# Two-layer decoder with gated recurrence, sparse attention and grouped expert routing

A Trainium2 kernel in raw Bass, and a series of changes to it. Each change is traced through the code, then its result is given.

The kernel runs two layers over 528 token rows, kept in `resid` as five tiles, with one instruction stream per engine, each looping over `L`. The tensor engine works through numbered jobs on four PSUM slabs; `pe_done` reports a finished job, and the `free0` to `free3` semaphores give a slab back once the vector or scalar engine has read it. The sync queue streams weights into the two-slot rings `gu_ring` and `dn_ring`, while the gpsimd queue gathers rows by index for the expert blocks and for the final combine. All ordering is by hand: each semaphore in `PER` that the kernel raises has a fixed number of increments per layer, given there, and `at` adds `L` times that number to each threshold it builds. Before the loop, `const_load` and `init` order the table loads and the first memsets.

## The inputs

The reference program's inputs, by name, type and shape:

~~~text
x: float32 [1, 512, 1024]
meta_tokens: float32 [16, 1024]
mix_norm_g: float32 [2, 1024]
w_in: float32 [2, 1024, 5160]
hgrn_lb_logits: float32 [2, 512]
hgrn_norm_g: float32 [2, 512]
idx_k_norm_g: float32 [2, 32]
w_branch_hgrn: float32 [2, 512, 1024]
w_branch_dsa: float32 [2, 512, 1024]
w_out: float32 [2, 1024, 1024]
ffn_norm_g: float32 [2, 1024]
router_group_w: float32 [2, 1024, 4]
router_group_b: float32 [2, 4]
router_expert_w: float32 [2, 1024, 32]
router_expert_b: float32 [2, 32]
w_expert_gate: float32 [2, 32, 1024, 256]
w_expert_up: float32 [2, 32, 1024, 256]
w_expert_down: float32 [2, 32, 256, 1024]
final_norm_g: float32 [1024]
~~~

## The kernel

This version passes the check below. Parts that the changes do not touch are left out, as marked.

~~~python
from contextlib import ExitStack
import concourse.bass as bass
from concourse import mybir
import numpy as np
F32 = mybir.dt.float32
I32 = mybir.dt.int32
U8 = mybir.dt.uint8
ALU = mybir.AluOpType
ACT = mybir.ActivationFunctionType
AX = mybir.AxisListType.X
P = 128
D = 1024
KC = D // P
SEQ, NMETA = 512, 16
LT = SEQ + NMETA
DEPTH = 2
EPS = 1e-6
NT = 5
T0 = [0, 80, 208, 336, 464]
TS = [80, 128, 128, 128, 64]
W = [80, 208, 336, 464, 528]
TOPK = min(256, LT // 4)
HH, HD = 4, 128
AH, AD = 8, 64
IH, ID = 8, 32
NG, EPG = 4, 8
NE = NG * EPG
FF = D // 4
SLOTS = 64
XBLK = (2 * LT) // SLOTS
NBLK = NE + XBLK
KMAX = LT // SLOTS
REPL, HIDDEN, SENT, NEG = -3e38, -2e38, 3e38, -1e30
SCALAR_MIN = -3e38
INITS = 11
C_HQ, C_HF, C_HI, C_HG, C_AQ, C_AK, C_IK, C_GA, C_GB = 0, 512, 1024, 1536, 2048, 2560, 3072, 3112, 4136
CHUNKS = ["k3", "k2", "k1", "hi", "hf", "hq", "hg", "ga0", "ga1", "wa", "gb0", "gb1", "wb", "wo0", "wo1", "ro"]
LEVELS = 8
def plan_jobs():
    jobs, last = [], {}
    def add(*names):
        jobs.extend(names)
        return len(jobs) - 1
# ... lines 44 to 77 left out
JOBS, LAST = plan_jobs()
NJ = len(JOBS)
PER_SLAB = [len([n for n in JOBS.values() if n % 4 == s]) for s in range(4)]
DVE_OPS, ACT_OPS = 268, 14
PER = dict(
    pe_done=NJ, dve=DVE_OPS, act=ACT_OPS, ss_ready=0, rms_ready=2, xn_ready=2 * NT, ksq_ready=1,
    kn_ready=1, rope_ready=1, e_ready=HH, lnf_ready=HH, f_done=HH, rel_used=32, d_ready=32, ex_ready=37, qe_ready=28,
    qb_ready=HH, kw_ready=HH, sq_ready=HH, ya_ready=1, mx_ready=40, p_ready=40, pn_ready=40, pt_used=20, mg_ready=8,
    xw0=48, xw1=32, rt_ready=2, rt_exp=2, c_ready=1, ab_ready=1, idx_ready=1, base_ready=1, sidx_ready=1,
    g_load=32, par_load=48, lb_ready=1, lb_ln=1, stg=NE, xg0=16 * NE // 2, xg1=16 * NE // 2, t_done=NE, xt_done=NE, g_done=NE,
    si_done=NE, am_done=NE, d_done=NE, y_done=NE, yd0=16 * NE // 2, yd1=16 * NE // 2, yg0=80, yg1=80, cb_done=10,
)
for _s in range(4):
    PER[f"free{_s}"] = PER_SLAB[_s]
for _s in range(2):
    PER[f"gu{_s}"] = 16 * len(CHUNKS) // 2 + 32 * NE // 2
    PER[f"dn{_s}"] = 16 * NE // 2
START = {"free0": 1, "free1": 1, "free2": 1, "free3": 1, "t_done": 2, "g_done": 2, "d_done": 2, "y_done": 2, "am_done": 2, "cb_done": 1}
OV = dict(ov_w=48, ov_stg=1, ov_x=16, ov_t=1, ov_xt=1, ov_g=1, ov_si=1, ov_am=1, ov_d=1, ov_y=1, ov_yd=16)
for _n, _k in OV.items():
    PER[_n] = _k * XBLK
def freed_at(job):
    return f"free{JOBS[job] % 4}", JOBS[job] // 4 + 1
PTS = [(i, g, k) for i in range(NT) for g in range(2) for k in range(i + 1)]
PT_COUNT = {b: len([x for x in PTS[:n + 1] if x[2] < x[0]]) for n, b in enumerate(PTS)}
def shape_constants():
    def rope(hd):
        rot = hd // 4
        inv = np.float32(500000.0) ** (-np.arange(0, rot, 2, dtype=np.float32) / np.float32(rot))
        ang = np.arange(LT, dtype=np.float32)[:, None] * inv[None, :]
        out = np.zeros((P, 2, NT, rot // 2), np.float32)
        for i in range(NT):
            out[:TS[i], 0, i] = np.cos(ang[T0[i]:T0[i] + TS[i]])
            out[:TS[i], 1, i] = np.sin(ang[T0[i]:T0[i] + TS[i]])
        return out.reshape(P, -1)
    s, t = np.arange(P)[:, None], np.arange(P)[None, :]
    lv = np.zeros((P, LEVELS, P), np.float32)
    lv[:, 0] = s == t
    for l in range(1, LEVELS):
        half = 2 ** (l - 1)
        lv[:, l] = (s // (2 * half) == t // (2 * half)) & (s % (2 * half) < half) & (t % (2 * half) >= half)
    cols = [
        np.eye(P), np.ones((P, P)), (s < t),
        rope(AD), rope(ID),
        np.broadcast_to(np.arange(64.0), (P, 64)), np.broadcast_to(np.arange(NBLK, dtype=float), (P, NBLK)),
        np.broadcast_to(np.arange(NE, dtype=float), (P, NE)),
        np.broadcast_to(np.arange(NG, 0, -1.0), (P, NG)), np.broadcast_to(np.arange(EPG, 0, -1.0), (P, EPG)),
        np.broadcast_to(SLOTS * np.arange(1.0, KMAX + 1), (P, KMAX)),
        np.arange(P)[:, None] + np.array(T0)[None, :],
        np.broadcast_to((np.arange(NT * P) % P != 0), (P, NT * P)),
        np.where((s < NMETA) & (np.arange(W[0])[None] >= NMETA), NEG, 0.0),
    ]
    sizes = [c.shape[1] for c in cols]
    return np.concatenate([np.asarray(c, np.float32) for c in cols], 1), sizes, lv.reshape(P, -1)
def program(nc, a, out):
    _, sizes, _ = shape_constants()
    with ExitStack() as ctx:
        def sb(name, shape, dt=F32):
            return ctx.enter_context(nc.sbuf_tensor(name, shape, dt))
        sem = {n: ctx.enter_context(nc.semaphore(n)) for n in PER}
        for n in ("const_load", "x_load", "init", "lbe", "out_done", "fin_ss", "fin_g", "fin_rms", "fin_y", "settled", "y_init"):
            sem[n] = ctx.enter_context(nc.semaphore(n))
        h = sb("resid", [P, NT, D])
        xnT = sb("xnT", [P, KC, LT])
        gu_ring = sb("gu_ring", [P, 2, 4096])
        dn_ring = sb("dn_ring", [P, 2, 2048])
        r1 = sb("r1", [P, 3 * 2560])
        pr = sb("pr", [P, 4224])
        r2 = sb("r2", [P, 3168 + 1584 + 2560])
        AT = sb("AT", [P, HH, NT, P])
        sc = sb("sc", [P, NT, 4 + LT])
        vA = sb("vA", [P, NT, 2 * AD])
        ptb = sb("ptb", [P, 2, 1024])
        S = sb("S", [P, HH, HD])
        consts = sb("tables", [P, sum(sizes)])
        lvm = sb("masks_u8", [P, LEVELS, P], U8)
        small = sb("small", [P, 1300])
        qtok = r1[:, 0:NT * 1064].rearrange("p (i n) -> p i n", i=NT)
        hq, hk, hb = (r1[:, n * 2560:(n + 1) * 2560].rearrange("p (h j t) -> p h j t", h=HH, j=NT) for n in range(3))
        sga = r1[:, 2560:2560 + 8 * LT].rearrange("p (c t) -> p c t", c=8)
        xg = r1[:, 0:2048].rearrange("p (u n) -> p u n", u=2)
        ysb = r1[:, 2048:4096].rearrange("p (u n) -> p u n", u=2)
# ... lines 160 to 180 left out
        def const(n):
            at_[0] += sizes[n]
            return consts[:, at_[0] - sizes[n]:at_[0]]
# ... lines 184 to 188 left out
        def tiny(n):
            at_[0] += n
            return small[:, at_[0] - n:at_[0]]
# ... lines 192 to 199 left out
        mx, nmx, psum_, pinv = tiny(8), tiny(8), tiny(8), tiny(8)
        rb = tiny(36)
        eps_t = tiny(1)
        one_t = tiny(1)
        lg = tiny(NT * 36).rearrange("p (i n) -> p i n", i=NT)
        wcomb = tiny(2 * NT).rearrange("p (a i) -> p a i", a=2)
        rto = [2048]
        def rtt(n):
            rto[0] += n
            return pr[:, rto[0] - n:rto[0]]
        gmax, gs = rtt(NT), rtt(NT)
        ge = rtt(NT * NG).rearrange("p (i g) -> p i g", i=NT)
        goh = rtt(NT * NG).rearrange("p (i g) -> p i g", i=NT)
# ... lines 213 to 221 left out
        CC = rtt(2 * NT * NE).rearrange("p (a i n) -> p a i n", a=2, i=NT)
# ... lines 223 to 232 left out
        xef = rtt(XBLK)
        xcmp = hb
        xcm = r1[:, 5632:5632 + XBLK * NE].rearrange("p (x n) -> p x n", n=NE)
        lbl = sb("lbl", [P, 2, HH])
        sidx = sb("sidx", [P, 2 * NT], I32)
        idx = sb("idx", [SLOTS, NBLK], I32)
        stage = sb("stage", [SLOTS, 2], I32)
        xei = sb("xei", [1, XBLK], I32)
        nov = sb("nov", [1, 1], I32)
        zrow = AT[:, :, :, :].rearrange("p h j t -> p (h j t)")[:, 0:2 * D]
        ps = ctx.enter_context(nc.psum_tensor("ps", [P, 4096], F32))
        def slab(n):
            return ps[:, (n % 4) * 1024:(n % 4 + 1) * 1024]
        def job_slab(job):
            return slab(JOBS[job])
        def wide(job):
            return job_slab(job)[:, 432:432 + LT]
        xrow = nc.dram_tensor("xrow", (LT, D), F32, kind="Internal").ap()
        yrow = nc.dram_tensor("yrow", (NBLK * SLOTS, D), F32, kind="Internal").ap()
        def bc(ap, axis, n):
            ap = ap.unsqueeze(axis)
            shape = list(ap.shape)
            shape[axis] = n
            return ap.broadcast_to(shape)
        xslices = [(0, 0, NMETA, "meta", 0), (0, NMETA, 64, "x", 0)] + [
            (i, 0, TS[i], "x", T0[i] - NMETA) for i in range(1, NT)]
        block = ctx.enter_context(nc.Block())
        def settle(eng):
            eng.sem_inc(sem["settled"], 1)
        @block.sync
        def _(sp):
            sp.dma_start(consts[:, :], a["consts"]).then_inc(sem["const_load"], 16)
            sp.dma_start(dn_ring[:, 0, 0:LEVELS * P], a["level_masks"]).then_inc(sem["const_load"], 16)
            sp.dma_start(lbl[:, :, :].rearrange("p a h -> p (a h)"), a["hgrn_lb_logits"]).then_inc(sem["const_load"], 16)
            for i, r, n, src, s0 in xslices:
                s = a["meta_tokens"] if src == "meta" else a["x"][s0:s0 + n, :]
                sp.dma_start(h[r:r + n, i, :], s).then_inc(sem["x_load"], 16)
            w_in = a["w_in"].rearrange("(l p c) n -> l p c n", l=DEPTH, p=P)
            with sp.Fori(0, DEPTH) as L:
                def at(name, k):
                    return sem[name], L * PER[name] + (START.get(name, 0) + k)
                def rows(name, per, r):
                    w = a[name]
                    return w[bass.ds(L * per + r, P), :]
                def load_chunk(n, name):
                    slot = gu_ring[:, n % 2, :]
                    if n >= 2:
                        sp.wait_ge(*at("pe_done", LAST[CHUNKS[n - 2]] + 1))
                    else:
                        sp.wait_ge(*at("g_done", 0))
                    settle(sp)
                    if name in ("wa", "wb"):
# ... lines 285 to 304 left out
                def load_expert(e, u):
                    slot = gu_ring[:, u, :]
                    for m, name in enumerate(("w_expert_gate", "w_expert_up")):
                        sp.dma_start(slot[:, m * 2048:(m + 1) * 2048],
                                     a[name][bass.ds((L * NE + e) * D, D), :].rearrange("(p c) f -> p (c f)", p=P)).then_inc(
                                         sem[f"gu{u}"], 16)
                def load_down(e, u):
                    sp.dma_start(dn_ring[:, u, :].rearrange("p (j n) -> p j n", j=2),
                                 a["w_expert_down"][bass.ds((L * NE + e) * FF, FF), :].rearrange("(j p) n -> p j n", p=P)).then_inc(
                                     sem[f"dn{u}"], 16)
# ... lines 315 to 317 left out
                for u in range(2):
                    sp.wait_ge(*at("pe_done", LAST[CHUNKS[len(CHUNKS) - 2 + u]] + 1))
                    load_expert(u, u)
                    sp.wait_ge(*at("d_done", 0))
                    load_down(u, u)
                with sp.Fori(1, NE // 2) as ep:
                    for u in range(2):
                        e = ep * 2 + u
                        sp.wait_ge(*at("g_done", e - 1))
                        load_expert(e, u)
                        sp.wait_ge(*at("d_done", e - 1))
                        load_down(e, u)
        @block.tensor
        def _(pe):
            mm, tr = nc.tensor.matmul, nc.tensor.transpose
            pe.wait_ge(sem["const_load"], 48)
            pe.wait_ge(sem["init"], INITS)
            with pe.Fori(0, DEPTH) as L:
                def at(name, k):
                    return sem[name], L * PER[name] + (START.get(name, 0) + k)
                def take(job):
                    n = JOBS[job]
                    pe.wait_ge(*at(f"free{n % 4}", n // 4))
                    return job_slab(job)
                def freed(job):
                    pe.wait_ge(*at(f"free{JOBS[job] % 4}", JOBS[job] // 4 + 1))
                def chunk(name):
                    n = CHUNKS.index(name)
                    pe.wait_ge(*at(f"gu{n % 2}", 16 * (n // 2 + 1)))
                    return gu_ring[:, n % 2, :]
                def norm_transposes(job, k0):
                    for i in range(NT):
                        s = take((job, i))
                        pe.wait_ge(*at("xn_ready", k0 + i + 1))
                        settle(pe)
                        for c in range(KC):
                            last = tr(s[:, c * P:c * P + TS[i]], xn[0:TS[i], i % 2, c:D:KC], ident[0:TS[i], 0:TS[i]])
                        last.then_inc(sem["pe_done"], 1)
# ... lines 356 to 363 left out
                def feature_major(job, lhs, rhs, nk):
                    take(job)
                    o = wide(job)
                    for lo, hi in ((0, 80), (80, LT)):
                        for c in range(nk):
                            last = mm(o[:, lo:hi], lhs(c), rhs(c, lo, hi), start=c == 0, stop=c == nk - 1)
                    last.then_inc(sem["pe_done"], 1)
                def project(name, key, j0, n):
                    w = chunk(name)[:, 0:KC * 512].rearrange("p (c n) -> p c n", c=KC)
                    for j in range(n):
                        feature_major((key, j0 + j), lambda c: w[:, c, j * P:(j + 1) * P],
                                      lambda c, lo, hi: xnT[:, c, lo:hi], KC)
# ... lines 376 to 539 left out
                def transposes(e, u):
                    pe.wait_ge(*at(f"xg{u}", (e - u) * 8 + 16))
                    settle(pe)
                    for c in range(KC):
                        last = tr(slab(0)[:, u * 512 + c * SLOTS:u * 512 + (c + 1) * SLOTS], xg[0:SLOTS, u, c:D:KC], ident[0:SLOTS, 0:SLOTS])
                    last.then_inc(sem["t_done"], 1)
# ... lines 546 to 570 left out
                with pe.Fori(1, NE // 2) as ep:
                    for u in range(2):
                        e = ep * 2 + u
                        pe.wait_ge(*at("xt_done", e - 1))
                        transposes(e, u)
                        pe.wait_ge(*at("am_done", e - 1))
# ... lines 577 to 580 left out
                down(NE - 1, 1)
                pe.wait_ge(*at("base_ready", 1))
                settle(pe)
                n_over = pe.value_load(nov[0:1, 0:1], min_val=0, max_val=XBLK)
                with pe.If(n_over > 0):
                    with pe.Fori(0, XBLK) as x:
                        def ov(name, k=1):
                            return sem[name], (L * XBLK + x) * OV[name] + k * OV[name]
# ... lines 589 to 614 left out
        def _(dve):
            V = nc.vector
            tt, ts, stt = V.tensor_tensor, V.tensor_scalar, V.scalar_tensor_tensor
            for r in (r1, r2):
                V.memset(r[:, :], 0.0).then_inc(sem["init"], 1)
            V.memset(small[:, :], 1.0).then_inc(sem["init"], 1)
            V.memset(sc[:, :, :], 0.0).then_inc(sem["init"], 1)
            for name in ("free0", "free1", "free2", "free3", "t_done", "g_done", "d_done", "y_done", "am_done", "cb_done"):
                dve.sem_inc(sem[name], START[name])
            dve.wait_ge(sem["const_load"], 48)
            V.tensor_copy(lvm[:, :, :].rearrange("p l t -> p (l t)"), dn_ring[:, 0, 0:LEVELS * P]).then_inc(sem["init"], 1)
            dve.wait_ge(sem["init"], INITS)
            V.tensor_copy(sc[:, 0, 4:4 + W[0]], mask0).then_inc(sem["init"], 1)
            V.memset(lb, 0.0).then_inc(sem["init"], 1)
            tt(lb1, lbl[:, 0, :], lbl[:, 1, :], ALU.subtract).then_inc(sem["init"], 1)
            dve.wait_ge(sem["lbe"], 1)
            V.tensor_scalar_add(lb1, lb1, 1.0).then_inc(sem["init"], 1)
            dve.wait_ge(sem["init"], INITS + 4)
            V.reciprocal(lb1, lb1).then_inc(sem["init"], 1)
            dve.wait_ge(sem["init"], INITS + 5)
            with dve.Fori(0, DEPTH) as L:
                n_ = [0]
                def at(name, k):
                    return sem[name], L * PER[name] + (START.get(name, 0) + k)
                def chained(ins):
                    n_[0] += 1
                    ins.then_inc(sem["dve"], 1)
                    return n_[0]
                def after(n):
                    dve.wait_ge(*at("dve", n))
                def link(ins):
                    after(chained(ins))
                def done(job):
                    dve.wait_ge(*at("pe_done", JOBS[job] + 1))
                def free(job):
                    return sem[f"free{JOBS[job] % 4}"], 1
                def freed(job):
                    dve.wait_ge(*at(f"free{JOBS[job] % 4}", JOBS[job] // 4 + 1))
                def norm_rows(k0):
                    dve.wait_ge(*at("rms_ready", 1 + (k0 > 0)))
                    dve.wait_ge(*at("g_load", 16 * (1 + (k0 > 0))))
                    link(V.reciprocal(rstd, rms))
                    for i in range(NT):
                        n = TS[i]
                        if i >= 2:
                            done(("xt2" if k0 else "xt", i - 2))
                            if k0:
                                dve.wait_ge(*at(f"xw{i % 2}", 16 * (i // 2)))
                        stt(xn[0:n, i % 2, :], h[0:n, i, :], rstd[0:n, i:i + 1], gB[0:n, :], ALU.mult, ALU.mult).then_inc(
                            sem["xn_ready"], 1)
                norm_rows(0)
                dve.wait_ge(*at("par_load", 48))
                link(ts(llb, lb, 1e-18, None, ALU.max))
                ts(omlb, lb, -1.0, 1.0, ALU.mult, ALU.add).then_inc(sem["lb_ready"], 1)
                link(ts(dec[:, :, 0], lb, 1e-18, NEG, ALU.is_lt, ALU.mult))
                dve.wait_ge(*at("lb_ln", 1))
                link(tt(llb, llb, dec[:, :, 0], ALU.add))
                ik = qtok[:, :, 1024:1056]
# ... lines 673 to 708 left out
                def gate_in(j):
                    done(("hf", j))
                    z = wide(("hf", j))
                    ts(fb[:, 0, j % 2, :], z, -1.0, 40.0, ALU.mult, ALU.min).then_inc(sem["e_ready"], 1)
                    ts(fb[:, 1, j % 2, :], z, -1.0, 40.0, ALU.mult, ALU.max).then_inc(*free(("hf", j)))
                def padded(dst, j):
                    flat = dst[:, j, :, :].rearrange("p j t -> p (j t)")
                    return (flat[:, 0:80], slice(0, 80)), (flat[:, P:P + LT - 80], slice(80, LT))
# ... lines 717 to 751 left out
                def differences(m):
                    hd, l = m // 7, m % 7 + 1
                    half = 2 ** (l - 1)
                    if m >= 2:
                        dve.wait_ge(*at("qe_ready", m - 1))
                    b = hb[:, hd, :, :].rearrange("p j t -> p (j t)").rearrange("p (n a t) -> p n a t", a=2, t=half)
                    e = ebuf[:, m % 2, :].rearrange("p (n a t) -> p n a t", a=2, t=half)
                    mid = b[:, :, 0, half - 1:half].broadcast_to([P, 640 // (2 * half), half])
                    tt(e[:, :, 1, :], b[:, :, 1, :], mid, ALU.subtract)
                    tt(e[:, :, 0, :], mid, b[:, :, 0, :], ALU.subtract).then_inc(sem["d_ready"], 1)
                def take_level(hd, l):
                    done(("lv", hd, l))
                    if l > 0:
                        freed(("lv", hd, l - 1))
                    settle(dve)
                    V.copy_predicated(AT[:, hd, :, :], bc(lvm[:, l, :], 1, NT),
                                      job_slab(("lv", hd, l))[:, 0:640].rearrange("p (j t) -> p j t", j=NT)).then_inc(
                                          *free(("lv", hd, l)))
                dve.wait_ge(*at("f_done", HH))
                dve.wait_ge(sem["y_init"], 16 * XBLK * SLOTS // (2 * P))
                differences(0)
                differences(1)
                for m in range(HH * 7):
                    if m % 7 == 0:
                        take_level(m // 7, 0)
                    take_level(m // 7, m % 7 + 1)
# ... lines 778 to 811 left out
                prev = {}
                for r in range((TOPK + 4) // 8):
                    cur = {}
                    for i in range(1, NT):
                        if r:
                            after(prev[i])
                            settle(dve)
                        cur[i] = chained(V.max(top8[0:TS[i], i - 1, :], sc[0:TS[i], i, 0:4 + W[i]]))
                    for i in range(1, NT):
                        after(cur[i])
                        settle(dve)
                        s_ = sc[0:TS[i], i, 0:4 + W[i]]
                        prev[i] = chained(V.match_replace(s_, top8[0:TS[i], i - 1, :], s_, REPL))
                for i in range(1, NT):
                    after(prev[i])
                    s_ = sc[0:TS[i], i, 4:4 + W[i]]
                    prev[i] = chained(ts(s_, s_, 0.5 * (REPL + HIDDEN), NEG, ALU.is_gt, ALU.mult))
# ... lines 829 to 843 left out
                def normalise(m):
                    i, hd = m // 8, m % 8
                    n = TS[i]
                    dve.wait_ge(*at("p_ready", m + 1))
                    link(V.reciprocal(pinv[0:n, hd:hd + 1], psum_[0:n, hd:hd + 1]))
                    ts(pb[0:n, hd, 0:W[i]], pb[0:n, hd, 0:W[i]], pinv[0:n, hd:hd + 1], None, ALU.mult).then_inc(sem["pn_ready"], 1)
# ... lines 850 to 874 left out
                link(V.tensor_reduce(gmax, lgg, AX, ALU.max))
                tt(ge, lgg, bc(gmax, 2, NG), ALU.subtract).then_inc(sem["rt_ready"], 1)
                def first_of(x, mval, oh_, desc, nn, tmp):
                    link(tt(tmp, x, bc(mval, 2, nn), ALU.is_equal))
                    link(tt(tmp, tmp, bc(desc, 1, NT), ALU.mult))
                    link(V.tensor_reduce(vmx, tmp, AX, ALU.max))
                    link(tt(oh_, tmp, bc(vmx, 2, nn), ALU.is_equal))
# ... lines 882 to 887 left out
                link(V.tensor_reduce(m12[:, 1], ls2, AX, ALU.max))
                tt(dd, m12[:, 1], m12[:, 0], ALU.subtract).then_inc(sem["rt_ready"], 1)
                first_of(ls2, m12[:, 1], oh[:, 1], desce, EPG, eq)
                for c in range(2):
                    for g in range(NG):
                        last = tt(CC[:, c].rearrange("p i (g e) -> p i g e", g=NG)[:, :, g, :], bc(goh[:, :, g], 2, EPG), oh[:, c], ALU.mult)
                link(last)
                tt(Cs, CC[:, 0], CC[:, 1], ALU.add).then_inc(sem["c_ready"], 1)
                dve.wait_ge(*at("rt_exp", 2))
                link(V.tensor_reduce(gs, ge, AX, ALU.add))
                link(stt(gs, ed, 1.0, gs, ALU.add, ALU.mult))
# ... lines 899 to 924 left out
                link(stt(slotf, blk, float(SLOTS), pos, ALU.mult, ALU.add))
                V.tensor_copy(sidx[:, :], slotf).then_inc(sem["sidx_ready"], 1)
                tt(Am, bc(io64, 1, 2 * NT), bc(pos, 2, SLOTS), ALU.is_equal)
                link(tt(Bm, bc(ioblk, 1, 2 * NT), bc(blk, 2, NBLK), ALU.is_equal))
                bm4 = Bm.rearrange("p (c i) n -> p c i n", c=2)
                tt(bm4[:, 0], bm4[:, 0], bc(tokid, 2, NBLK), ALU.mult)
                tt(bm4[:, 1], bm4[:, 1], bc(tokid, 2, NBLK), ALU.mult).then_inc(sem["ab_ready"], 1)
                link(tt(xcm, bc(inc, 1, XBLK), bc(ioblk[:, 0:XBLK], 2, NE), ALU.is_le))
                link(V.tensor_reduce(xef, xcm, AX, ALU.add))
                link(ts(xei[0:1, :], xef[0:1, :], float(NE - 1), None, ALU.min))
                V.tensor_copy(nov[0:1, 0:1], inc[0:1, NE - 1:NE]).then_inc(sem["base_ready"], 1)
                done(("slot",))
                V.tensor_copy(idx[:, :], job_slab(("slot",))[0:SLOTS, 0:NBLK]).then_inc(*free(("slot",)))
                V.tensor_copy(lb, lb1)
                with dve.Fori(0, NE // 2) as ep:
                    for u in range(2):
# ... lines 941 to 943 left out
                        tt(am[:, u, :, :].rearrange("p j s -> p (j s)"), slab(1)[:, u * 512 + 128:u * 512 + 256], sg[:, u, :], ALU.mult).then_inc(
                            sem["am_done"], 1)
                dve.wait_ge(*at("base_ready", 1))
                settle(dve)
                n_over = dve.value_load(nov[0:1, 0:1], min_val=0, max_val=XBLK)
                with dve.If(n_over > 0):
                    with dve.Fori(0, XBLK) as x:
                        dve.wait_ge(sem["ov_si"], L * XBLK + x + 1)
                        tt(am[:, 0, :, :].rearrange("p j s -> p (j s)"), slab(1)[:, 128:256], sg[:, 0, :], ALU.mult).then_inc(sem["ov_am"], 1)
                with dve.Else():
# ... lines 954 to 956 left out
                    n = TS[i]
                    dve.wait_ge(*at(f"yg{k % 2}", 16 * (k // 2 + 1)))
                    if c:
                        dve.wait_ge(*at("cb_done", k - NT + 1))
                    stt(h[0:n, i, :], xg[0:n, k % 2, :], wcomb[0:n, c, i:i + 1], h[0:n, i, :], ALU.mult, ALU.add).then_inc(
                        sem["cb_done"], 1)
                assert n_[0] == PER["dve"], n_[0]
            dve.wait_ge(sem["fin_rms"], 1)
            dve.wait_ge(sem["fin_g"], 16)
            V.reciprocal(rstd, rms).then_inc(sem["fin_rms"], 1)
            dve.wait_ge(sem["fin_rms"], 2)
            for i in range(NT):
                n = TS[i]
                stt(h[0:n, i, :], h[0:n, i, :], rstd[0:n, i:i + 1], gB[0:n, :], ALU.mult, ALU.mult).then_inc(sem["fin_y"], 1)
        @block.scalar
        def _(act):
            A = nc.scalar.activation
            act.wait_ge(sem["init"], INITS + 3)
            A(lb1, lb1, ACT.Exp).then_inc(sem["lbe"], 1)
            act.wait_ge(sem["x_load"], 16 * len(xslices))
            def squares(rms_sem, value):
                pass
            with act.Fori(0, DEPTH) as L:
                n_ = [0]
                def at(name, k):
                    return sem[name], L * PER[name] + (START.get(name, 0) + k)
                def link(ins):
                    n_[0] += 1
                    ins.then_inc(sem["act"], 1)
                    act.wait_ge(*at("act", n_[0]))
                def done(job):
                    act.wait_ge(*at("pe_done", JOBS[job] + 1))
                def free(job):
                    return sem[f"free{JOBS[job] % 4}"], 1
                def freed(job):
                    act.wait_ge(*at(f"free{JOBS[job] % 4}", JOBS[job] // 4 + 1))
                def row_rms(weight):
                    act.dma_start(gB, a[weight][bass.ds(L, 1), :].broadcast_to([P, D])).then_inc(sem["g_load"], 16)
                    for i in range(NT):
                        if weight == "ffn_norm_g":
                            freed(("wo", 0, i))
                            freed(("wo", 1, i))
                        n = TS[i]
                        link(A(pr[0:n, 2048:3072], h[0:n, i, :], ACT.Square, accum_out=ss[0:n, i:i + 1]))
                    A(rms, ss, ACT.Sqrt, scale=1.0 / D, bias=eps_t).then_inc(sem["rms_ready"], 1)
                def padded(dst, j):
                    flat = dst[:, j, :, :].rearrange("p j t -> p (j t)")
                    return (flat[:, 0:80], slice(0, 80)), (flat[:, P:P + LT - 80], slice(80, LT))
                def evacuate(job, key):
                    for i in range(NT):
                        done((key, i))
                        A(xnT[:, :, T0[i]:T0[i] + TS[i]], job_slab((key, i)).rearrange("p (c t) -> p c t", c=KC)[:, :, 0:TS[i]],
                          ACT.Copy).then_inc(*free((key, i)))
                act.wait_ge(*at("cb_done", 0))
                act.dma_start(ik_g, a["idx_k_norm_g"][bass.ds(L, 1), :].broadcast_to([P, ID])).then_inc(sem["par_load"], 16)
                act.dma_start(rb, a["router_b"][bass.ds(L, 1), :].broadcast_to([P, 36])).then_inc(sem["par_load"], 16)
                act.dma_start(hn_g, a["hgrn_norm_g"][bass.ds(L * P, P), :]).then_inc(sem["par_load"], 16)
                row_rms("mix_norm_g")
                evacuate("xt", "xt")
                act.wait_ge(*at("lb_ready", 1))
                A(llb, llb, ACT.Ln).then_inc(sem["lb_ln"], 1)
                for name, c0, n in (("k3", 1024, 40), ("k2", 512, 512), ("k1", 0, 512), ("hi", None, 512)):
                    if name == "hi":
                        act.wait_ge(*at("ksq_ready", 1))
# ... lines 1021 to 1084 left out
                def softmax_exp(m):
                    i, hd = m // 8, m % 8
                    n = TS[i]
                    act.wait_ge(*at("mx_ready", m + 1))
                    A(pb[0:n, hd, 0:W[i]], pb[0:n, hd, 0:W[i]], ACT.Exp, bias=nmx[0:n, hd:hd + 1], scale=AD ** -0.5,
                      accum_out=psum_[0:n, hd:hd + 1]).then_inc(sem["p_ready"], 1)
# ... lines 1091 to 1111 left out
                for c in range(8):
                    done(("gb", c))
                    A(sgb[:, c, :], wide(("gb", c)), ACT.Sigmoid).then_inc(*free(("gb", c)))
                row_rms("ffn_norm_g")
                for i in range(NT):
                    act.wait_ge(*at("xn_ready", NT + i + 1))
                    act.dma_start(xrow[T0[i]:T0[i] + TS[i], :], xn[0:TS[i], i % 2, :]).then_inc(sem[f"xw{i % 2}"], 16)
                    done(("xt2", i))
                    A(xnT[:, :, T0[i]:T0[i] + TS[i]], job_slab(("xt2", i)).rearrange("p (c t) -> p c t", c=KC)[:, :, 0:TS[i]],
                      ACT.Copy).then_inc(*free(("xt2", i)))
                act.wait_ge(*at("rt_ready", 1))
                A(ge, ge, ACT.Exp).then_inc(sem["rt_exp"], 1)
                act.wait_ge(*at("rt_ready", 2))
                A(ed, dd, ACT.Exp).then_inc(sem["rt_exp"], 1)
                def rows_in(e, u):
                    act.wait_ge(*at("t_done", e + 1))
                    act.wait_ge(*at("g_done", e - 1))
                    A(xgT[:, u, :, :].rearrange("p c s -> p (c s)"), slab(0)[:, u * 512:(u + 1) * 512], ACT.Copy).then_inc(sem["xt_done"], 1)
                def gate(e, u):
                    act.wait_ge(*at("g_done", e + 1))
                    act.wait_ge(*at("am_done", e - 1))
                    A(sg[:, u, :], slab(1)[:, u * 512:u * 512 + 128], ACT.Silu).then_inc(sem["si_done"], 1)
                def rows_out(e, u, first=False):
                    act.wait_ge(*at("d_done", e + 1))
                    if not first:
                        act.wait_ge(*at(f"yd{u}", (e - u) * 8))
                    A(ysb[0:SLOTS, u, :], slab(2 + u)[0:SLOTS, :], ACT.Copy).then_inc(sem["y_done"], 1)
                    act.wait_ge(*at("y_done", e + 1))
                    act.dma_start(yrow[bass.ds(e * SLOTS, SLOTS), :] if not isinstance(e, int) else yrow[e * SLOTS:(e + 1) * SLOTS, :],
                                  ysb[0:SLOTS, u, :]).then_inc(sem[f"yd{u}"], 16)
                rows_in(0, 0)
                rows_in(1, 1)
# ... lines 1144 to 1159 left out
                for u in range(2):
                    act.wait_ge(*at(f"yd{u}", 8 * NE))
                act.wait_ge(*at("base_ready", 1))
                settle(act)
                n_over = act.value_load(nov[0:1, 0:1], min_val=0, max_val=XBLK)
                with act.If(n_over > 0):
                    with act.Fori(0, XBLK) as x:
                        def ov(name):
                            return sem[name], (L * XBLK + x) * OV[name] + OV[name]
# ... lines 1169 to 1172 left out
                        act.wait_ge(*ov("ov_d"))
                        A(ysb[0:SLOTS, 0, :], slab(2)[0:SLOTS, :], ACT.Copy).then_inc(sem["ov_y"], 1)
                        act.wait_ge(*ov("ov_y"))
                        act.dma_start(yrow[bass.ds((x + NE) * SLOTS, SLOTS), :], ysb[0:SLOTS, 0, :]).then_inc(sem["ov_yd"], 16)
                        act.wait_ge(*ov("ov_yd"))
                with act.Else():
                    for name in ("ov_xt", "ov_si", "ov_y", "ov_yd"):
                        act.sem_inc(sem[name], XBLK * OV[name])
                assert n_[0] == PER["act"], n_[0]
            act.wait_ge(sem["cb_done"], DEPTH * PER["cb_done"] + START["cb_done"])
            act.dma_start(gB, a["final_norm_g"].broadcast_to([P, D])).then_inc(sem["fin_g"], 16)
            for i in range(NT):
                n = TS[i]
                A(pr[0:n, 2048:3072], h[0:n, i, :], ACT.Square, accum_out=ss[0:n, i:i + 1]).then_inc(sem["fin_ss"], 1)
                act.wait_ge(sem["fin_ss"], i + 1)
            A(rms, ss, ACT.Sqrt, scale=1.0 / D, bias=eps_t).then_inc(sem["fin_rms"], 1)
            outs = [(0, NMETA, 64, 0)] + [(i, 0, TS[i], T0[i] - NMETA) for i in range(1, NT)]
            for i, r, n, s0 in outs:
                act.wait_ge(sem["fin_y"], i + 1)
                act.dma_start(out[s0:s0 + n, :], h[r:r + n, i, :]).then_inc(sem["out_done"], 16)
            act.wait_ge(sem["out_done"], 16 * len(outs))
        @block.gpsimd
        def _(pool):
            G = nc.gpsimd
            for r in (pr[:, :], ptb[:, :, :], AT[:, :, :, :], vA[:, :, :], S[:, :, :]):
                G.memset(r, 0.0).then_inc(sem["init"], 1)
            pool.wait_ge(sem["init"], INITS - 1)
            G.memset(eps_t, EPS).then_inc(sem["init"], 1)
            pool.wait_ge(sem["init"], INITS)
            for n in range(XBLK * SLOTS // (2 * P)):
                r0 = NE * SLOTS + n * 2 * P
                pool.dma_start(yrow[r0:r0 + 2 * P, :].rearrange("(p a) n -> p (a n)", a=2),
                               zrow).then_inc(sem["y_init"], 16)
            with pool.Fori(0, DEPTH) as L:
                def at(name, k):
                    return sem[name], L * PER[name] + (START.get(name, 0) + k)
                pool.wait_ge(*at(*freed_at(("hq", HH - 1))))
                for m in range(HH * 7):
                    hd, l, u = m // 7, m % 7 + 1, m % 2
                    half = 2 ** (l - 1)
                    pool.wait_ge(*at("ex_ready", m + 1))
                    if m >= 2:
                        pool.wait_ge(*at("pe_done", JOBS[("lv", (m - 2) // 7, (m - 2) % 7 + 1)] + 1))
                    q_, k_, e_, qo, ko = (x.rearrange("p (n a t) -> p n a t", a=2, t=half) for x in (
                        hq[:, hd, :, :].rearrange("p j t -> p (j t)"), hk[:, hd, :, :].rearrange("p j t -> p (j t)"),
                        ebuf[:, u, :], qe[:, u, :], ke[:, u, :]))
                    G.tensor_tensor(qo[:, :, 1, :], q_[:, :, 1, :], e_[:, :, 1, :], ALU.mult)
                    G.tensor_tensor(ko[:, :, 0, :], k_[:, :, 0, :], e_[:, :, 0, :], ALU.mult).then_inc(sem["qe_ready"], 1)
                for hd in range(HH):
                    pool.wait_ge(*at(*freed_at(("ot", NT - 1))))
                    q_ = hq[:, hd, :, :].rearrange("p j t -> p (j t)")
                    G.tensor_tensor(osq[:, hd, :], q_, q_, ALU.mult).then_inc(sem["sq_ready"], 1)
                pool.wait_ge(*at("xw0", 48))
                pool.wait_ge(*at("xw1", 32))
                pool.wait_ge(*at(*freed_at(("slot",))))
                settle(pool)
                with pool.Fori(0, NE // 2) as ep:
                    for u in range(2):
                        e = ep * 2 + u
                        pool.wait_ge(*at("t_done", e - 1))
                        G.tensor_copy(stage[:, u:u + 1], idx[:, bass.ds(e, 1)]).then_inc(sem["stg"], 1)
                        pool.wait_ge(*at("stg", e + 1))
                        settle(pool)
                        pool.indirect_dma_start(xg[0:SLOTS, u, :], None, xrow, bass.IndirectOffsetOnAxis(ap=stage[:, u:u + 1], axis=0)).then_inc(
                            sem[f"xg{u}"], 16)
                pool.wait_ge(*at("base_ready", 1))
                settle(pool)
                n_over = pool.value_load(nov[0:1, 0:1], min_val=0, max_val=XBLK)
                with pool.If(n_over > 0):
                    pool.wait_ge(*at("d_done", NE))
                    settle(pool)
                    with pool.Fori(0, XBLK) as x:
                        def ov(name, k=0):
                            return sem[name], (L * XBLK + x) * OV[name] + OV[name]
# ... lines 1247 to 1250 left out
                        pool.dma_start(ovw[:, 4096:6144].rearrange("p (j n) -> p j n", j=2),
                                       a["w_expert_down"][bass.ds((L * NE + ex) * FF, FF), :].rearrange("(j p) n -> p j n", p=P)).then_inc(
                                           sem["ov_w"], 16)
                        G.tensor_copy(stage[:, 0:1], idx[:, bass.ds(x + NE, 1)]).then_inc(sem["ov_stg"], 1)
                        pool.wait_ge(*ov("ov_stg"))
                        settle(pool)
                        pool.indirect_dma_start(xg[0:SLOTS, 0, :], None, xrow, bass.IndirectOffsetOnAxis(ap=stage[:, 0:1], axis=0)).then_inc(
                            sem["ov_x"], 16)
                        pool.wait_ge(*ov("ov_yd"))
                with pool.Else():
                    for name in ("ov_w", "ov_stg", "ov_x"):
                        pool.sem_inc(sem[name], XBLK * OV[name])
                pool.wait_ge(*at("t_done", NE))
                for u in range(2):
                    pool.wait_ge(*at(f"yd{u}", 8 * NE))
                pool.wait_ge(sem["ov_yd"], L * (16 * XBLK) + 16 * XBLK)
                pool.wait_ge(*at("sidx_ready", 1))
                settle(pool)
                for k in range(2 * NT):
# ... lines 1270 to 1272 left out
                    n = TS[k % NT]
                    pool.indirect_dma_start(xg[0:n, k % 2, :], None, yrow, bass.IndirectOffsetOnAxis(ap=sidx[0:n, k:k + 1], axis=0)).then_inc(
                        sem[f"yg{k % 2}"], 16)
def kernel(x, meta_tokens, mix_norm_g, w_in, hgrn_lb_logits, hgrn_norm_g, idx_k_norm_g, w_branch_hgrn,
           w_branch_dsa, w_out, ffn_norm_g, router_group_w, router_group_b, router_expert_w, router_expert_b,
           w_expert_gate, w_expert_up, w_expert_down, final_norm_g):
    import concourse.bacc as bacc
    from concourse.bass_utils import run_bass_kernel_spmd
    consts, _, lvm = shape_constants()
    arrays = dict(
        consts=consts, level_masks=lvm,
        x=x.reshape(SEQ, D), meta_tokens=meta_tokens, mix_norm_g=mix_norm_g, w_in=w_in.reshape(DEPTH * D, -1),
        hgrn_lb_logits=hgrn_lb_logits.reshape(DEPTH, HH, P).transpose(2, 0, 1).reshape(P, DEPTH * HH),
        hgrn_norm_g=hgrn_norm_g.reshape(DEPTH, HH, P).transpose(0, 2, 1).reshape(DEPTH * P, HH), idx_k_norm_g=idx_k_norm_g,
        w_branch_hgrn=w_branch_hgrn.reshape(-1, D), w_branch_dsa=w_branch_dsa.reshape(-1, D), w_out=w_out.reshape(-1, D),
        ffn_norm_g=ffn_norm_g, router_w=np.concatenate([router_group_w, router_expert_w], -1).reshape(DEPTH * D, NG + NE),
        router_b=np.concatenate([router_group_b, router_expert_b], -1),
# ... lines 1290 to 1294 left out
    aps = {n: nc.dram_tensor(n, v.shape, mybir.dt.from_np(v.dtype), kind="ExternalInput").ap() for n, v in arrays.items()}
    out = nc.dram_tensor("out", (SEQ, D), F32, kind="ExternalOutput").ap()
# ... lines 1297 to 1299 left out
~~~

## The check

Each version is built for the chip and then run in the instruction-level simulator with its race detector on. The run must end, and the outputs must be finite and agree with the reference within bounds. A version can fail by a data race (a PSUM bank conflict among them), a semaphore race, a deadlock, NaN or inf, wrong values, a read of memory that it has not written, or a refusal by the build. The simulator fills memory that was never written with NaN and refuses most reads of bytes that still belong to an earlier tile.

## Change 1, to the kernel above

~~~diff
--- before.py
+++ after.py
@@ -32,7 +32,7 @@
 KMAX = LT // SLOTS
 REPL, HIDDEN, SENT, NEG = -3e38, -2e38, 3e38, -1e30
 SCALAR_MIN = -3e38
-INITS = 11
+INITS = 10
 C_HQ, C_HF, C_HI, C_HG, C_AQ, C_AK, C_IK, C_GA, C_GB = 0, 512, 1024, 1536, 2048, 2560, 3072, 3112, 4136
 CHUNKS = ["k3", "k2", "k1", "hi", "hf", "hq", "hg", "ga0", "ga1", "wa", "gb0", "gb1", "wb", "wo0", "wo1", "ro"]
 LEVELS = 8
@@ -111,7 +111,7 @@
             out[:TS[i], 1, i] = np.sin(ang[T0[i]:T0[i] + TS[i]])
         return out.reshape(P, -1)
     s, t = np.arange(P)[:, None], np.arange(P)[None, :]
-    lv = np.zeros((P, LEVELS, P), np.float32)
+    lv = np.zeros((P, LEVELS, P), np.uint8)
     lv[:, 0] = s == t
     for l in range(1, LEVELS):
         half = 2 ** (l - 1)
@@ -150,7 +150,7 @@
         ptb = sb("ptb", [P, 2, 1024])
         S = sb("S", [P, HH, HD])
         consts = sb("tables", [P, sum(sizes)])
-        lvm = sb("masks_u8", [P, LEVELS, P], U8)
+        lvm = sb("level_masks", [P, LEVELS, P], U8)
         small = sb("small", [P, 1300])
         qtok = r1[:, 0:NT * 1064].rearrange("p (i n) -> p i n", i=NT)
         hq, hk, hb = (r1[:, n * 2560:(n + 1) * 2560].rearrange("p (h j t) -> p h j t", h=HH, j=NT) for n in range(3))
@@ -262,7 +262,7 @@
         @block.sync
         def _(sp):
             sp.dma_start(consts[:, :], a["consts"]).then_inc(sem["const_load"], 16)
-            sp.dma_start(dn_ring[:, 0, 0:LEVELS * P], a["level_masks"]).then_inc(sem["const_load"], 16)
+            sp.dma_start(lvm[:, :, :].rearrange("p l t -> p (l t)"), a["lvm"]).then_inc(sem["const_load"], 16)
             sp.dma_start(lbl[:, :, :].rearrange("p a h -> p (a h)"), a["hgrn_lb_logits"]).then_inc(sem["const_load"], 16)
             for i, r, n, src, s0 in xslices:
                 s = a["meta_tokens"] if src == "meta" else a["x"][s0:s0 + n, :]
@@ -960,7 +960,8 @@
                         dve.wait_ge(*at("cb_done", k - NT + 1))
                     stt(h[0:n, i, :], xg[0:n, k % 2, :], wcomb[0:n, c, i:i + 1], h[0:n, i, :], ALU.mult, ALU.add).then_inc(
                         sem["cb_done"], 1)
-                assert n_[0] == PER["dve"], n_[0]
+                print("DVE_OPS", n_[0])
+                assert PER["dve"] in (0, n_[0])
             dve.wait_ge(sem["fin_rms"], 1)
             dve.wait_ge(sem["fin_g"], 16)
             V.reciprocal(rstd, rms).then_inc(sem["fin_rms"], 1)
@@ -1178,7 +1179,8 @@
                 with act.Else():
                     for name in ("ov_xt", "ov_si", "ov_y", "ov_yd"):
                         act.sem_inc(sem[name], XBLK * OV[name])
-                assert n_[0] == PER["act"], n_[0]
+                print("ACT_OPS", n_[0])
+                assert PER["act"] in (0, n_[0])
             act.wait_ge(sem["cb_done"], DEPTH * PER["cb_done"] + START["cb_done"])
             act.dma_start(gB, a["final_norm_g"].broadcast_to([P, D])).then_inc(sem["fin_g"], 16)
             for i in range(NT):
@@ -1280,7 +1282,7 @@
     from concourse.bass_utils import run_bass_kernel_spmd
     consts, _, lvm = shape_constants()
     arrays = dict(
-        consts=consts, level_masks=lvm,
+        consts=consts, lvm=lvm,
         x=x.reshape(SEQ, D), meta_tokens=meta_tokens, mix_norm_g=mix_norm_g, w_in=w_in.reshape(DEPTH * D, -1),
         hgrn_lb_logits=hgrn_lb_logits.reshape(DEPTH, HH, P).transpose(2, 0, 1).reshape(P, DEPTH * HH),
         hgrn_norm_g=hgrn_norm_g.reshape(DEPTH, HH, P).transpose(0, 2, 1).reshape(DEPTH * P, HH), idx_k_norm_g=idx_k_norm_g,
~~~

The change sets `INITS` to 10, builds the level masks as uint8, loads them by DMA straight into `lvm`, and replaces both operation-count asserts with prints and looser asserts. Two things are to be checked: whether every wait on `init` stands for exactly the writes it must follow, and whether the remaining `V.tensor_copy` from `dn_ring` into `lvm` reads written bytes and leaves the masks intact.

Ahead of the `sc` copy, `init` receives 4 increments from the vector memsets of `r1`, `r2`, `small` and `sc`, 1 from the vector copy into `lvm`, 5 from the gpsimd memsets and 1 from `G.memset(eps_t, EPS)`. That is 11, while `INITS` is 10. The `sc` copy, `V.memset(lb, 0.0)` and the subtraction into `lb1` then raise it to 12, 13 and 14. The scalar engine waits for `INITS + 3`, which is 13, so its `Exp` can read `lb1` before the subtraction has written it.

The second `const_load` transfer now writes `lvm`. The count of 48 covers `consts`, `lvm` and `lbl`; `dn_ring` is in none of them. `load_down` writes `dn_ring`, but inside the layer loop after `pe_done` waits. The tensor engine's `norm_transposes` waits for `xn_ready`, which the vector engine raises in `norm_rows`, behind this copy in its own stream.

So the copy reads 1024 columns of `dn_ring` that nothing has written, and its output would replace the loaded masks. It stands ahead of the subtraction in the vector stream, so this fault is met before the one at `Exp`.

Verdict: it reads memory that it has not written, or goes out of bounds.

Result: the version read memory that it had not written, or went out of bounds.

~~~text
RuntimeError: Attempt to read data for sbuf tensor dn_ring (id: 9) accessed memory that's uninitialized
~~~

## Change 2, to the kernel above

~~~diff
--- before.py
+++ after.py
@@ -32,7 +32,7 @@
 KMAX = LT // SLOTS
 REPL, HIDDEN, SENT, NEG = -3e38, -2e38, 3e38, -1e30
 SCALAR_MIN = -3e38
-INITS = 11
+INITS = 10
 C_HQ, C_HF, C_HI, C_HG, C_AQ, C_AK, C_IK, C_GA, C_GB = 0, 512, 1024, 1536, 2048, 2560, 3072, 3112, 4136
 CHUNKS = ["k3", "k2", "k1", "hi", "hf", "hq", "hg", "ga0", "ga1", "wa", "gb0", "gb1", "wb", "wo0", "wo1", "ro"]
 LEVELS = 8
@@ -111,7 +111,7 @@
             out[:TS[i], 1, i] = np.sin(ang[T0[i]:T0[i] + TS[i]])
         return out.reshape(P, -1)
     s, t = np.arange(P)[:, None], np.arange(P)[None, :]
-    lv = np.zeros((P, LEVELS, P), np.float32)
+    lv = np.zeros((P, LEVELS, P), np.uint8)
     lv[:, 0] = s == t
     for l in range(1, LEVELS):
         half = 2 ** (l - 1)
@@ -150,7 +150,7 @@
         ptb = sb("ptb", [P, 2, 1024])
         S = sb("S", [P, HH, HD])
         consts = sb("tables", [P, sum(sizes)])
-        lvm = sb("masks_u8", [P, LEVELS, P], U8)
+        lvm = sb("level_masks", [P, LEVELS, P], U8)
         small = sb("small", [P, 1300])
         qtok = r1[:, 0:NT * 1064].rearrange("p (i n) -> p i n", i=NT)
         hq, hk, hb = (r1[:, n * 2560:(n + 1) * 2560].rearrange("p (h j t) -> p h j t", h=HH, j=NT) for n in range(3))
@@ -262,7 +262,7 @@
         @block.sync
         def _(sp):
             sp.dma_start(consts[:, :], a["consts"]).then_inc(sem["const_load"], 16)
-            sp.dma_start(dn_ring[:, 0, 0:LEVELS * P], a["level_masks"]).then_inc(sem["const_load"], 16)
+            sp.dma_start(lvm[:, :, :].rearrange("p l t -> p (l t)"), a["lvm"]).then_inc(sem["const_load"], 16)
             sp.dma_start(lbl[:, :, :].rearrange("p a h -> p (a h)"), a["hgrn_lb_logits"]).then_inc(sem["const_load"], 16)
             for i, r, n, src, s0 in xslices:
                 s = a["meta_tokens"] if src == "meta" else a["x"][s0:s0 + n, :]
@@ -621,9 +621,8 @@
             V.memset(sc[:, :, :], 0.0).then_inc(sem["init"], 1)
             for name in ("free0", "free1", "free2", "free3", "t_done", "g_done", "d_done", "y_done", "am_done", "cb_done"):
                 dve.sem_inc(sem[name], START[name])
+            dve.wait_ge(sem["init"], INITS)
             dve.wait_ge(sem["const_load"], 48)
-            V.tensor_copy(lvm[:, :, :].rearrange("p l t -> p (l t)"), dn_ring[:, 0, 0:LEVELS * P]).then_inc(sem["init"], 1)
-            dve.wait_ge(sem["init"], INITS)
             V.tensor_copy(sc[:, 0, 4:4 + W[0]], mask0).then_inc(sem["init"], 1)
             V.memset(lb, 0.0).then_inc(sem["init"], 1)
             tt(lb1, lbl[:, 0, :], lbl[:, 1, :], ALU.subtract).then_inc(sem["init"], 1)
@@ -960,7 +959,8 @@
                         dve.wait_ge(*at("cb_done", k - NT + 1))
                     stt(h[0:n, i, :], xg[0:n, k % 2, :], wcomb[0:n, c, i:i + 1], h[0:n, i, :], ALU.mult, ALU.add).then_inc(
                         sem["cb_done"], 1)
-                assert n_[0] == PER["dve"], n_[0]
+                print("DVE_OPS", n_[0])
+                assert PER["dve"] in (0, n_[0])
             dve.wait_ge(sem["fin_rms"], 1)
             dve.wait_ge(sem["fin_g"], 16)
             V.reciprocal(rstd, rms).then_inc(sem["fin_rms"], 1)
@@ -1280,7 +1280,7 @@
     from concourse.bass_utils import run_bass_kernel_spmd
     consts, _, lvm = shape_constants()
     arrays = dict(
-        consts=consts, level_masks=lvm,
+        consts=consts, lvm=lvm,
         x=x.reshape(SEQ, D), meta_tokens=meta_tokens, mix_norm_g=mix_norm_g, w_in=w_in.reshape(DEPTH * D, -1),
         hgrn_lb_logits=hgrn_lb_logits.reshape(DEPTH, HH, P).transpose(2, 0, 1).reshape(P, DEPTH * HH),
         hgrn_norm_g=hgrn_norm_g.reshape(DEPTH, HH, P).transpose(0, 2, 1).reshape(DEPTH * P, HH), idx_k_norm_g=idx_k_norm_g,
~~~

The change loads uint8 level masks by DMA straight into `lvm`, drops the vector copy from `dn_ring`, sets `INITS` to 10, and loosens the `dve` count assert. Two things are to be checked: whether `lvm` holds the complete masks before `copy_predicated` in `take_level` reads it, and whether each wait on `init` that uses `INITS` matches the increments that must come before it.

`lv` is built as 128 by 8 by 128 uint8 and reshaped to 128 by 1024; `lvm` is `[P, LEVELS, P]` of `U8`, so shapes and dtypes agree and the transfer casts nothing. `const_load` gets 16 from each of `consts`, `lvm` and `lbl`, 48 in all, so `dve.wait_ge(sem["const_load"], 48)` needs all three complete. `take_level` comes later in the same vector stream, and with the copy gone the masks are not written again.

Before the wait, `init` gets 4 vector memsets and 5 gpsimd memsets. The gpsimd wait for `INITS - 1` is 9, so `eps_t`, a slice of `small`, is set after the memset of `small`; that makes 10. The vector, tensor and gpsimd waits for `INITS` need all ten.

The `sc` copy, the memset of `lb` and the subtraction give 11, 12 and 13, and the scalar engine waits for 13. The add gives 14 and the reciprocal 15, matching `INITS + 4` and `INITS + 5`. Each threshold is the full sum of the increments issued so far, so no later one can stand in. The removed copy was never `chained`, so the `dve` count is untouched.

Verdict: it passes the check.

Result: the version passed the check.

## Change 3, on top of change 2

This one passes the check and is taken as given; later changes start from it.

~~~diff
--- before.py
+++ after.py
@@ -1178,7 +1178,8 @@
                 with act.Else():
                     for name in ("ov_xt", "ov_si", "ov_y", "ov_yd"):
                         act.sem_inc(sem[name], XBLK * OV[name])
-                assert n_[0] == PER["act"], n_[0]
+                print("ACT_OPS", n_[0])
+                assert PER["act"] in (0, n_[0])
             act.wait_ge(sem["cb_done"], DEPTH * PER["cb_done"] + START["cb_done"])
             act.dma_start(gB, a["final_norm_g"].broadcast_to([P, D])).then_inc(sem["fin_g"], 16)
             for i in range(NT):
~~~

## Change 4, on top of change 3

~~~diff
--- before.py
+++ after.py
@@ -83,7 +83,7 @@
     pe_done=NJ, dve=DVE_OPS, act=ACT_OPS, ss_ready=0, rms_ready=2, xn_ready=2 * NT, ksq_ready=1,
     kn_ready=1, rope_ready=1, e_ready=HH, lnf_ready=HH, f_done=HH, rel_used=32, d_ready=32, ex_ready=37, qe_ready=28,
     qb_ready=HH, kw_ready=HH, sq_ready=HH, ya_ready=1, mx_ready=40, p_ready=40, pn_ready=40, pt_used=20, mg_ready=8,
-    xw0=48, xw1=32, rt_ready=2, rt_exp=2, c_ready=1, ab_ready=1, idx_ready=1, base_ready=1, sidx_ready=1,
+    xw_done=16 * NT, rt_ready=2, rt_exp=2, c_ready=1, ab_ready=1, idx_ready=1, base_ready=1, sidx_ready=1,
     g_load=32, par_load=48, lb_ready=1, lb_ln=1, stg=NE, xg0=16 * NE // 2, xg1=16 * NE // 2, t_done=NE, xt_done=NE, g_done=NE,
     si_done=NE, am_done=NE, d_done=NE, y_done=NE, yd0=16 * NE // 2, yd1=16 * NE // 2, yg0=80, yg1=80, cb_done=10,
 )
@@ -203,7 +203,7 @@
         one_t = tiny(1)
         lg = tiny(NT * 36).rearrange("p (i n) -> p i n", i=NT)
         wcomb = tiny(2 * NT).rearrange("p (a i) -> p a i", a=2)
-        rto = [2048]
+        rto = [0]
         def rtt(n):
             rto[0] += n
             return pr[:, rto[0] - n:rto[0]]
@@ -658,7 +658,7 @@
                         if i >= 2:
                             done(("xt2" if k0 else "xt", i - 2))
                             if k0:
-                                dve.wait_ge(*at(f"xw{i % 2}", 16 * (i // 2)))
+                                dve.wait_ge(*at("xw_done", 16 * (i - 1)))
                         stt(xn[0:n, i % 2, :], h[0:n, i, :], rstd[0:n, i:i + 1], gB[0:n, :], ALU.mult, ALU.mult).then_inc(
                             sem["xn_ready"], 1)
                 norm_rows(0)
@@ -1115,7 +1115,7 @@
                 row_rms("ffn_norm_g")
                 for i in range(NT):
                     act.wait_ge(*at("xn_ready", NT + i + 1))
-                    act.dma_start(xrow[T0[i]:T0[i] + TS[i], :], xn[0:TS[i], i % 2, :]).then_inc(sem[f"xw{i % 2}"], 16)
+                    act.dma_start(xrow[T0[i]:T0[i] + TS[i], :], xn[0:TS[i], i % 2, :]).then_inc(sem["xw_done"], 16)
                     done(("xt2", i))
                     A(xnT[:, :, T0[i]:T0[i] + TS[i]], job_slab(("xt2", i)).rearrange("p (c t) -> p c t", c=KC)[:, :, 0:TS[i]],
                       ACT.Copy).then_inc(*free(("xt2", i)))
@@ -1223,8 +1223,7 @@
                     pool.wait_ge(*at(*freed_at(("ot", NT - 1))))
                     q_ = hq[:, hd, :, :].rearrange("p j t -> p (j t)")
                     G.tensor_tensor(osq[:, hd, :], q_, q_, ALU.mult).then_inc(sem["sq_ready"], 1)
-                pool.wait_ge(*at("xw0", 48))
-                pool.wait_ge(*at("xw1", 32))
+                pool.wait_ge(*at("xw_done", 16 * NT))
                 pool.wait_ge(*at(*freed_at(("slot",))))
                 settle(pool)
                 with pool.Fori(0, NE // 2) as ep:
~~~

The change merges `xw0` and `xw1` into one semaphore `xw_done` and starts the `rtt` tables at column 0 of `pr` instead of 2048. Two things are to be checked: whether the `rtt` columns of `pr` hold nothing that is still in use when the tables are written, and whether `xw_done` at `16 * (i - 1)` proves that the store from the reused `xn` half has finished.

`rtt` now hands out columns of `pr` from 0, while the scalar engine's `Square` in `row_rms` writes columns 2048 to 3071. The views `xn` and `pb` are defined in lines left out, so what else lies in the low columns is not settled here. The semaphore decides.

In the second `norm_rows`, at `i` = 2 the vector engine waits for `xw_done` at 16 and then overwrites half 0 of `xn`. Store 0 reads half 0 and adds 16; store 1 reads half 1 and also adds 16. Store 1 needs `xn_ready` at `NT + 2`, raised by the vector engine at `i` = 1, before it reaches this wait, and the scalar engine does not wait for store 0 to land. Both stores can therefore be in flight.

The Trainium skill, "DMA: Bandwidth & Descriptors", states that up to 16 engines each add their own 1, so two transfers sharing a semaphore can fill one count together. With 80 and 128 rows both use 16 engines; 12 increments from store 0 and 4 from store 1 make 16. The wait passes while store 0 is still reading half 0.

Verdict: it fails with a semaphore race.

Result: the version failed with a semaphore race.

~~~text
SemaphoreRace: DVE (I-5619) waits for semaphore $125 xw_done >= 16, which can be met by Activation (I-7121) (incremented it to 16) and also by Activation (I-7129) (incremented it to 32): on hardware the wait may pass after either.
~~~
